# A change to a kernel

A Trainium2 kernel in Tile for eight cores. Each change is traced through the code before it is run; then its result is given, and at the end why.

## The inputs

From the reference program:

~~~python
D_MODEL = 2048
BATCH = 1
SEQ = 512
DEPTH = 1
CHUNK = 64
N_BRANCH = 4
BRANCH_W = D_MODEL // 4
GMLP_BLOCK = 128
GMLP_GROUPS = 4
GMLP_GW = BRANCH_W // GMLP_GROUPS
HEAD_DIM = 64
N_Q_HEADS = BRANCH_W // HEAD_DIM
N_KV_HEADS = 2
Q_PER_KV = N_Q_HEADS // N_KV_HEADS
WINDOW = 128
WIN_CHUNKS = WINDOW // CHUNK
POOL_WINDOWS = (2, 4, 8, 16)
POOL_GROUPS = 4
POOL_GW = BRANCH_W // POOL_GROUPS
POOL_OUT_GW = D_MODEL // POOL_GROUPS
CONV_W = 31
D_FF = -(-8 * D_MODEL // (3 * 256)) * 256
IN_A = 2 * BRANCH_W
IN_B_Q = N_Q_HEADS * HEAD_DIM
IN_B_KV = N_KV_HEADS * HEAD_DIM
IN_B = IN_B_Q + 2 * IN_B_KV
IN_C = BRANCH_W
IN_D = 2 * BRANCH_W
D_IN = IN_A + IN_B + IN_C + IN_D
NEG = float(np.finfo(np.float32).min)
kernel_name = "hybrid_gated_parallel_mixers_chunk_causal"
_drawn_inputs = setup_float32
def setup_float32(seed: int = 0) -> dict:
    key = jax.random.key(0)
    ks = jax.random.split(key, 32)
    L, D = DEPTH, D_MODEL
    def nrm(k, shape, scale):
        return jax.random.normal(k, shape, jnp.float32) * scale
    def gain(k, shape):
        return 1.0 + nrm(k, shape, 0.05)
    return {
        "x": nrm(ks[0], (BATCH, SEQ, D), 1.0),
        "norm_mix_pre": gain(ks[1], (L, D)),
        "norm_mix_post": gain(ks[2], (L, D)),
        "norm_ffn_pre": gain(ks[3], (L, D)),
        "norm_ffn_post": gain(ks[4], (L, D)),
        "w_in": nrm(ks[5], (L, D, D_IN), D ** -0.5),
        "a_vnorm_g": gain(ks[6], (L, BRANCH_W)),
        "a_vnorm_b": nrm(ks[7], (L, BRANCH_W), 0.02),
        "a_w_s": nrm(ks[8], (L, GMLP_GROUPS, GMLP_BLOCK, GMLP_BLOCK), GMLP_BLOCK ** -0.5),
        "a_b_s": gain(ks[9], (L, GMLP_GROUPS, GMLP_BLOCK)),
        "a_w_out": nrm(ks[10], (L, BRANCH_W, D), BRANCH_W ** -0.5),
        "b_sinks": nrm(ks[11], (L, N_Q_HEADS), 0.5),
        "b_w_out": nrm(ks[12], (L, BRANCH_W, D), BRANCH_W ** -0.5),
        "c_w_map": nrm(ks[13], (L, POOL_GROUPS, POOL_GW, POOL_OUT_GW), POOL_GW ** -0.5),
        "c_scale": gain(ks[14], (L, D)),
        "d_w_dw": nrm(ks[15], (L, CONV_W, BRANCH_W), CONV_W ** -0.5),
        "d_b_dw": nrm(ks[16], (L, BRANCH_W), 0.02),
        "d_ln_g": gain(ks[17], (L, BRANCH_W)),
        "d_ln_b": nrm(ks[18], (L, BRANCH_W), 0.02),
        "d_w_out": nrm(ks[19], (L, BRANCH_W, D), BRANCH_W ** -0.5),
        "w_gate": nrm(ks[20], (L, N_BRANCH, D, D), D ** -0.5),
        "b_gate": nrm(ks[21], (L, N_BRANCH, D), 0.02),
        "w_o": nrm(ks[22], (L, D, D), D ** -0.5),
        "w_ffn_in": nrm(ks[23], (L, D, 2 * D_FF), D ** -0.5),
        "w_ffn_out": nrm(ks[24], (L, D_FF, D), D_FF ** -0.5),
    }
def setup_float32(seed=0):
    import zlib
    import numpy as np
    out = dict(_drawn_inputs(seed))
    spreads = {}
    factors = {'a_vnorm_g': 3.343,
     'a_vnorm_b': 8.0,
     'a_b_s': 3.03,
     'b_sinks': 8.0,
     'd_b_dw': 3.766,
     'd_ln_g': 2.732,
     'd_ln_b': 8.0,
     'b_gate': 8.0}
    for name, (base, spread) in spreads.items():
        noise = np.random.default_rng([zlib.crc32(name.encode()), seed]).standard_normal(out[name].shape)
        drawn = base * np.exp(spread * noise) if base else spread * noise
        out[name] = __import__('jax').numpy.asarray(drawn.astype(out[name].dtype))
    for name, factor in factors.items():
        out[name] = (out[name] * factor).astype(out[name].dtype)
    return out
def setup_inputs():
    return {k: jnp.asarray(v).astype(jnp.bfloat16) for k, v in setup_float32(0).items()}
~~~

## The kernel

This version passes the check below.

~~~python
import ml_dtypes
import numpy as np
import concourse.bass as bass
from concourse import mybir
AX = ("core_a", "core_b", "hbm")
G = [list(range(8))]
BF = mybir.dt.bfloat16
F32 = mybir.dt.float32
ACT = mybir.ActivationFunctionType
ALU = mybir.AluOpType
X = mybir.AxisListType.X
D = 2048
KB = 1024
def input_shard_spec():
    last = (None, None, AX)
    return {
        "w_in": last, "w_gate": (None, None, None, AX), "b_gate": last,
        "a_w_out": last, "b_w_out": last, "d_w_out": last, "w_o": last, "w_ffn_out": last,
        "c_scale": (None, AX), "norm_mix_post": (None, AX),
        "norm_ffn_pre": (None, AX), "norm_ffn_post": (None, AX),
    }
def _tables():
    band = np.zeros((8, 128, 4, 64), np.float32)
    for pid in range(8):
        for g, w in enumerate((2, 4, 8, 16)):
            for t in range(64):
                T = pid * 64 + t
                cnt = min(T + 1, w)
                for s in range(T - cnt + 1, T + 1):
                    row = s - pid * 64 if s >= pid * 64 else 64 + s - (pid - 1) * 64
                    band[pid, row, g, t] += 1.0 / cnt
                band[pid, t, g, t] -= 1.0
    par = np.ones((8, 128, 1), np.float32)
    par[0::2, 64:] = 0.0
    mask = np.zeros((8, 1, 4, 64), np.float32)
    mask[0] = -1e30
    return band.astype(ml_dtypes.bfloat16), par, mask.astype(ml_dtypes.bfloat16)
def kernel(tc, ins, outs):
    nc = tc.nc
    out = outs[0]
    I = ins
    pid = nc.sync.partition_id()
    pid_pe = nc.tensor.partition_id()
    band_np, par_np, mask_np = _tables()
    band_d = nc.inline_tensor(band_np)
    par_d = nc.inline_tensor(par_np)
    mask_d = nc.inline_tensor(mask_np)
    id_d = nc.inline_tensor(np.eye(128, dtype=np.float32).astype(ml_dtypes.bfloat16))
    import contextlib
    with contextlib.ExitStack() as st:
        P = st.enter_context(tc.sbuf_pool(name="sb", bufs=1))
        PP = st.enter_context(tc.tile_pool(name="ps", bufs=1, space=bass.MemoryType.PSUM))
        st.enter_context(tc.manual_schedule())
        def T(name, shape, dt, off):
            return P.tile(shape, dt, name=name, tag=name, offset=off)
        class Arena:
            def __init__(self, lo, hi):
                self.o, self.hi = lo, hi
            def __call__(self, name, shape, dt):
                n = int(np.prod(shape[1:])) * (2 if dt == BF else 4)
                t = T(name, shape, dt, self.o)
                self.o += (n + 31) // 32 * 32
                assert self.o <= self.hi, (name, self.o, self.hi)
                return t
        def ps_mm():
            return PP.tile([128, 512], F32, name="mm", tag="mm", bufs=4)
        def ps_mx():
            return PP.tile([128, 512], F32, name="mx", tag="mx", bufs=2)
        def ps_tr32():
            return PP.tile([128, 512], F32, name="tr32", tag="tr", bufs=2)
        def ps_tr():
            return PP.tile([128, 1024], BF, name="tr", tag="tr", bufs=2)
        V, S_, PL, PE, SP = nc.vector, nc.scalar, nc.gpsimd, nc.tensor, nc.sync
        r0 = Arena(0, 45 * KB)
        xt = [r0(f"xt{i}", [128, D], BF) for i in range(2)]
        r0.o = 24 * KB
        w_in = r0("w_in", [128, 16, 416], BF)
        zh = r0("zh", [128, 8, 416], BF)
        hT = T("hT", [128, 16, 256], BF, 45 * KB)
        h1 = T("h1", [128, 2, 16, 128], BF, 53 * KB)
        hx = T("hx", [128, 2, 2, 128], BF, 102 * KB)
        vro = T("vro", [2, 128], BF, 103 * KB + 128)
        gow = T("gow", [128, 2], F32, 103 * KB + 384)
        sto = T("sto", [128, 2], F32, 103 * KB)
        sti = T("sti", [128, 8, 2], F32, 103 * KB + 64)
        wg = T("wg", [128, 4, 16, 256], BF, 61 * KB)
        sg = T("sg", [128, 4, 2, 512], BF, 94 * KB)
        mo1 = T("mo1", [128, 8, 64], BF, 102 * KB)
        mo2 = T("mo2", [128, 8, 64], BF, 103 * KB)
        sq = T("sq", [128, D], BF, 104 * KB)
        mT1 = T("mT1", [128, 8, 8, 64], BF, 104 * KB)
        mT2 = T("mT2", [128, 8, 8, 64], BF, 112 * KB)
        mx = Arena(120 * KB, 144 * KB)
        dg = [T(f"dg{i}", [128, 31, 128], BF, o) for i, o in enumerate((144 * KB, 152 * KB, 160 * KB + 512))]
        prod = T("prod", [128, 31, 64], F32, 178688)
        acc = T("acc", [128, 64], F32, 186624)
        rest = Arena(160 * KB + 512, 191 * KB)
        wo = rest("wo", [128, 16, 256], BF)
        wp = rest("wp", [128, 3, 4, 256], BF)
        yg_off = rest.o
        assert yg_off == 178688, yg_off
        yg = rest("yg", [128, 4, 256], F32)
        x1 = rest("x1", [128, 4, 256], F32)
        wc = rest("wc", [128, 256], BF)
        csc = rest("csc", [128, 256], BF)
        xs = rest("xs", [128, 4, 256], BF)
        ident = rest("ident", [128, 128], BF)
        vr = rest("vr", [16, 128], BF)
        vr2 = rest("vr2", [64, 128], BF)
        vT = rest("vT", [128, 48], F32)
        gpo = rest("gpo", [128, 256], BF)
        gfo = rest("gfo", [128, 256], BF)
        half = rest("half", [128, 2], F32)
        eps = rest("eps", [128, 1], F32)
        fnc = rest("fnc", [1, 16], BF)
        fnf = rest("fnf", [1, 8], F32)
        dmy = rest("dmy", [1, 8], F32)
        sm = rest("sm", [128, 96], F32)
        onr = rest("onr", [1, 128], BF)
        wrm = T("wrm", [128, 512], BF, 111 * KB)
        zsb = T("zsb", [64, 9, 416], BF, 112 * KB)
        dq = [T(f"dq{i}", [128, 128], BF, 110 * KB + 256 * i) for i in range(4)]
        rb = T("rb", [128, 512], BF, 108 * KB)
        aw = mx("aw", [64, 4, 128], BF)
        band = mx("band", [128, 4, 64], BF)
        vg = mx("vg", [128, 512], BF)
        vb = mx("vb", [128, 512], BF)
        snk = mx("snk", [128, 4], BF)
        wdw = mx("wdw", [31, 512], BF)
        par = mx("par", [128, 1], F32)
        mrow = mx("mrow", [1, 256], BF)
        bsr = mx("bsr", [64, 4], BF)
        wdT = mx("wdT", [128, 4, 31], BF)
        kv = mx("kv", [128, 4, 2, 64], BF)
        qb = mx("qb", [128, 4, 2, 64], BF)
        wsT = mx("wsT", [128, 4, 64], BF)
        smc = [0]
        def small(n, name):
            t = sm[:, smc[0]:smc[0] + n]
            smc[0] += n
            assert smc[0] <= 96
            return t
        def rsqrt(dst, src, n, scale, eps):
            V.tensor_scalar(dst, src, scale, eps, ALU.mult, ALU.add)
            PL.tensor_tensor(dst, dst, half[0:dst.shape[0], 0:n], ALU.pow)
        class Exchange:
            def __init__(self, *outs_, n):
                self.cm = tc.collective(replica_groups=G, shared_outs=list(outs_), sems=n)
                self.cc = self.cm.__enter__()
                self.n, self.i = n, 0
            def send(self, *pairs, pat="R p f -> S p R f", kw="repeat"):
                cc, inc, sem = self.cc, 0, self.cc.sems[self.i]
                self.i += 1
                for d, s_ in pairs:
                    inc += cc.remote_dma_broadcast_einops(d, s_, remote_sem=sem, **{kw: pat})
                cc.wait_inc(sem, inc, acquire=[d for d, _ in pairs])
                if self.i == self.n:
                    self.cm.__exit__(None, None, None)
        xin = I["x"]
        w_in_v = I["w_in"][0, :, :].rearrange("(k p) c -> p k c", p=128)
        def load_x(t, c=slice(0, D)):
            SP.dma_start(out=xt[t][:, c], in_=xin[0, t * 128:(t + 1) * 128, c])
        def load_xs(t):
            SP.dma_start(out=xs[:, t:t + 2, :],
                         in_=xin[0, t * 128:(t + 2) * 128, bass.ds(pid * 256, 256)].rearrange("(t p) c -> p t c", p=128))
        def load_win(q):
            SP.dma_start(out=w_in[:, 4 * q:4 * q + 4, :], in_=w_in_v[:, 4 * q:4 * q + 4, :])
        nc.scalar.dma_start(out=ident[:], in_=id_d[:, :])
        nc.scalar.dma_start(out=vr[0:16, :], in_=I["norm_mix_pre"][0, :].rearrange("(k p) -> k p", p=128))
        nc.scalar.dma_start(out=wdw[:], in_=I["d_w_dw"][0, :, :])
        V.memset(wrm[:], 1.0)
        V.memset(dmy[:], 0.0)
        S_.activation(dmy[:], dmy[:], ACT.Sqrt)
        V.memset(half[:], -0.5)
        V.memset(eps[:], 1e-6)
        V.memset(vr2[:], 0.0)
        V.memset(zsb[:, 0, :], 0.0)
        V.memset(onr[:], 1.0)
        PL.memset(qb[:], 0.0)
        exz = Exchange(h1[:], sti[:], zh[:], n=4)
        load_x(0, slice(0, 1024))
        load_x(0, slice(1024, 2048))
        load_win(0)
        load_x(1, slice(0, 1024))
        load_x(1, slice(1024, 2048))
        load_xs(2)
        SP.dma_start(out=vro[:], in_=I["norm_mix_pre"][0, bass.ds(pid * 256, 256)].rearrange("(k p) -> k p", p=128))
        load_win(1)
        load_win(2)
        load_win(3)
        p0 = (pid % 2) * 64
        def load_gate(b, q):
            SP.dma_start(out=wg[:, b, 8 * q:8 * q + 8, :],
                         in_=I["w_gate"][0, b, 1024 * q:1024 * q + 1024, :].rearrange("(k p) c -> p k c", p=128))
        tiny = [
            (vr2[18:26, :], I["b_gate"][0, :, :].rearrange("b (k p) -> (b k) p", p=128)),
            (vr2[16:18, :], I["norm_ffn_pre"][0, :].rearrange("(k p) -> k p", p=128)),
            (vr2[26:30, :], I["d_b_dw"][0, :].rearrange("(k p) -> k p", p=128)),
            (vr2[34:38, :], I["d_ln_g"][0, :].rearrange("(k p) -> k p", p=128)),
            (vr2[38:42, :], I["d_ln_b"][0, :].rearrange("(k p) -> k p", p=128)),
            (aw[:, :, 0:64], I["a_w_s"][0, :, bass.ds(p0, 64), bass.ds(p0, 64)].rearrange("g i j -> i g j")),
            (aw[:, :, 64:128], I["a_w_s"][0, :, bass.ds(p0, 64), 0:64].rearrange("g i j -> i g j")),
            (par[:], par_d[bass.ds(pid, 1), :, :].rearrange("o p c -> (o p) c")),
        ]
        for d, s_ in tiny:
            SP.dma_start(out=d, in_=s_)
        def fence(ap):
            SP.dma_start(out=fnc[0:1, 0:8], in_=ap)
        gT = vT[:, 0:16]
        r4 = small(4, "r4")
        ss4 = small(4, "ss4")
        def sqs(t):
            S_.activation(sq[:], xt[t][:], ACT.Square, accum_out=ss4[:, t:t + 1])
        def ms(t):
            V.tensor_scalar(ss4[:, t:t + 2], ss4[:, t:t + 2], 1.0 / D, 1e-6, ALU.mult, ALU.add)
            S_.activation(ss4[:, t:t + 2], ss4[:, t:t + 2], ACT.Sqrt)
        def rinv(t):
            V.reciprocal(r4[:, t:t + 2], ss4[:, t:t + 2])
            for u in range(t, t + 2):
                V.tensor_scalar(dq[u][:], ident[:], r4[:, u:u + 1], None, ALU.mult)
        def rbc(hf):
            rbp = ps_tr32()
            for t in range(2):
                PE.matmul(rbp[:, t * 128:t * 128 + 128], wrm[:, 0:128], dq[2 * hf + t][:], start=True, stop=True)
            V.tensor_copy(rb[:, hf * 256:hf * 256 + 256], rbp[:, 0:256])
        def hscale(k0, k1):
            hv = hT[:, k0:k1, :]
            V.tensor_tensor(hv, hv, rb[:, 0:256].unsqueeze(1).to_broadcast([128, k1 - k0, 256]), ALU.mult)
        def hscale1(t):
            hv = h1[:, t - 2, :, :]
            V.tensor_tensor(hv, hv, rb[:, t * 128:t * 128 + 128].unsqueeze(1).to_broadcast([128, 16, 128]), ALU.mult)
        def own():
            tr = ps_tr()
            PE.transpose(tr[0:128, 0:2], vro[0:2, :], ident[0:2, 0:2])
            V.tensor_copy(gow[:], tr[:, 0:2])
            tp = ps_tr32()
            for t in range(2):
                for kk in range(2):
                    o = (2 * t + kk) * 128
                    PE.matmul(tp[:, o:o + 128], xs[:, 2 + t, kk * 128:kk * 128 + 128], ident[:], start=True, stop=True)
            return tp
        def own_send(tp):
            for t in range(2):
                V.tensor_tensor(hx[:, t, :, :], tp[:, t * 256:t * 256 + 256].rearrange("p (k t) -> p k t", k=2),
                                gow[:].unsqueeze(2).to_broadcast([128, 2, 128]), ALU.mult)
                S_.activation(sq[:, 0:256], xs[:, 2 + t, :], ACT.Square, accum_out=sto[:, t:t + 1])
                exz.send((h1[:, t, :, :].rearrange("p (r k) t -> p r (k t)", k=2), hx[:, t, :, :].rearrange("p k t -> p (k t)")))
            exz.send((sti[:], sto[:]))
        def xpose(t, mid=None):
            for q in range(4):
                tp = ps_mm()
                for j in range(4):
                    k = q * 4 + j
                    PE.matmul(tp[:, j * 128:(j + 1) * 128], xt[t][:, k * 128:(k + 1) * 128],
                              ident[:], start=True, stop=True)
                if q == 0 and mid:
                    mid()
                V.tensor_tensor(hT[:, q * 4:q * 4 + 4, t * 128:(t + 1) * 128],
                                tp[:].rearrange("p (k t) -> p k t", k=4),
                                gT[:, q * 4:q * 4 + 4].unsqueeze(2).to_broadcast([128, 4, 128]), ALU.mult)
        zps = {}
        def zproj(t, ks=range(16)):
            if 0 in ks:
                zps[t] = ps_mx() if t < 2 else ps_mm()
            zp = zps[t]
            for k in ks:
                PE.matmul(zp[:, 0:416], hT[:, k, t * 128:(t + 1) * 128] if t < 2 else h1[:, t - 2, k, :], w_in[:, k, :], start=(k == 0), stop=(k == 15))
            if 15 not in ks:
                return
            S_.activation(zsb[:, 1 + 2 * t, :], zp[0:64, 0:416], ACT.Identity, scale=r4[0:64, t:t + 1])
            S_.activation(zsb[:, 2 + 2 * t, :], zp[64:128, 0:416], ACT.Identity, scale=r4[64:128, t:t + 1])
        def diag(g, eng, k0=0, k1=31):
            n = k1 - k0
            eng.tensor_tensor(dg[g][:, k0:k1, :], ident[:].unsqueeze(1).to_broadcast([128, n, 128]),
                              wdT[:, g, k0:k1].unsqueeze(2).to_broadcast([128, n, 128]), ALU.mult)
        wps = ps_mx()
        def warm(n):
            for _ in range(n):
                PE.matmul(wps[:], wrm[:, 0:128], wrm[:], start=True, stop=True)
        warm(6)
        def g_prep():
            tr = ps_tr()
            PE.transpose(tr[0:128, 0:16], vr[0:16, :], ident[0:16, 0:16])
            V.tensor_copy(gT, tr[:, 0:16])
        def conv_prep():
            tr = ps_tr()
            for g in range(4):
                PE.transpose(tr[:, g * 32:g * 32 + 31], wdw[:, g * 128:(g + 1) * 128], ident[0:31, 0:31])
            V.tensor_scalar(wdT[:], tr[:, 0:128].rearrange("p (g k) -> p g k", g=4)[:, :, 0:31], 0.5, None, ALU.mult)
            diag(0, PL)
        def vec_prep():
            tr = ps_tr()
            PE.transpose(tr[0:128, 0:64], vr2[0:64, :], ident[0:64, 0:64])
            V.tensor_copy(vT[:, 16:48], tr[:, 16:48])
            V.tensor_scalar(vT[:, 18:26], vT[:, 18:26], 0.5, None, ALU.mult)
            tr = ps_tr()
            for g in range(4):
                PE.transpose(tr[:, g * 64:g * 64 + 64], aw[:, g, :], ident[0:64, 0:64])
            V.tensor_scalar(wsT[:], tr[:, 0:256].rearrange("p (g i) -> p g i", g=4), par[:, 0:1], None, ALU.mult)
        sqs(0)
        sqs(1)
        xpose(0, g_prep)
        conv_prep()
        zproj(0, range(4))
        warm(1)
        xpose(1)
        tp = own()
        zproj(1, range(4))
        zproj(0, range(4, 8))
        own_send(tp)
        SP.dma_start(out=fnf[0:1, 0:2], in_=sto[0:1, 0:2])
        for i in range(4):
            load_gate((0, 2)[i // 2], i % 2)
        load_xs(0)
        for d, s_ in (
            (mrow[:], mask_d[bass.ds(pid, 1), :, :, :].rearrange("o p g t -> (o p) (g t)")),
            (bsr[:], I["a_b_s"][0, :, bass.ds(p0, 64)].rearrange("g i -> i g")),
            (band[:], band_d[bass.ds(pid, 1), :, :, :].rearrange("o p g t -> (o p) g t")),
        ):
            SP.dma_start(out=d, in_=s_)
        SP.dma_start(out=wp[:, 0, :, :], in_=I["a_w_out"][0, :, :].rearrange("(k p) c -> p k c", p=128))
        diag(1, PL)
        ms(0)
        diag(2, V, 0, 12)
        rinv(0)
        diag(2, V, 12, 24)
        zproj(1, range(4, 8))
        zproj(0, range(8, 12))
        zproj(1, range(8, 12))
        zproj(0, range(12, 16))
        zproj(1, range(12, 16))
        rbc(0)
        V.tensor_reduce(ss4[:, 2:4], sti[:].rearrange("p r s -> p s r"), X, ALU.add)
        ms(2)
        hscale(0, 8)
        rinv(2)
        zproj(2)
        hscale(8, 16)
        zproj(3, range(8))
        vec_prep()
        diag(2, V, 24, 31)
        zproj(3, range(8, 16))
        rbc(1)
        hscale1(2)
        hscale1(3)
        S_.activation(dmy[:], dmy[:], ACT.Gelu)
        exz.send((zh[0:64, :, :], zsb[:, 1:9, :]), (zh[64:128, :, :], zsb[:, 0:8, :]), pat="R P S F -> S P R F", kw="rearrange")
        def gate_gen():
            pend = []
            for hf in range(2):
                hs = slice(hf * 256, hf * 256 + 256)
                for b in (0, 2, 1, 3):
                    for ct in range(2):
                        ps = ps_mm()
                        for k in range(16):
                            PE.matmul(ps[:, 0:256], wg[:, b, k, ct * 128:(ct + 1) * 128],
                                      hT[:, k, :] if hf == 0 else h1[:, :, k, :], start=(k == 0), stop=(k == 15))
                            if k == 7 and pend:
                                pend.pop()()
                            if k < 15:
                                yield
                        def ev(ps=ps, b=b, ct=ct, hs=hs):
                            c = 18 + b * 2 + ct
                            S_.activation(sg[:, b, ct, hs], ps[:, 0:256], ACT.Tanh, scale=0.5, bias=vT[:, c:c + 1])
                        pend.append(ev)
                        yield
            while pend:
                pend.pop()()
        gg = gate_gen()
        filled = [0]
        def fill(n=10 ** 6):
            for _ in range(n):
                filled[0] += 1
                if next(gg, "end") == "end":
                    break
        fence(zh[0:1, 0, 0:8])
        SP.dma_start(out=vg[:], in_=I["a_vnorm_g"][0, :].partition_broadcast(128))
        SP.dma_start(out=vb[:], in_=I["a_vnorm_b"][0, :].partition_broadcast(128))
        for i in range(2):
            SP.dma_start(out=snk[64 * i:64 * i + 64, :],
                         in_=I["b_sinks"][0, :].rearrange("(p two) -> two p", two=2)[i, :].partition_broadcast(64))
        for i in range(2):
            load_gate(1, i)
        for i, nm in ((1, "b_w_out"), (2, "d_w_out")):
            SP.dma_start(out=wp[:, i, :, :], in_=I[nm][0, :, :].rearrange("(k p) c -> p k c", p=128))
        SP.dma_start(out=wc[:], in_=I["c_w_map"][0, bass.ds(pid // 2, 1), :, bass.ds((pid % 2) * 256, 256)].rearrange("o p c -> (o p) c"))
        SP.dma_start(out=csc[:], in_=I["c_scale"][0, :].partition_broadcast(128))
        for i in range(2):
            load_gate(3, i)
        wfa = [T(f"wfa{q}", [128, 4, 768], BF, q * 6 * KB) for q in range(4)]
        wfb = [T(f"wfb{q}", [128, 4, 640], BF, 24 * KB + q * 5 * KB) for q in range(4)]
        wf = I["w_ffn_in"]
        def load_cols(dst, q, c0, n, src):
            SP.dma_start(out=dst[q][:, :, c0:c0 + n],
                         in_=wf[0, 512 * q:512 * q + 512, bass.ds(pid * 704 + src, n)].rearrange("(k p) c -> p k c", p=128))
        def load_wfa(i):
            load_cols(wfa, i // 2, 384 * (i % 2), 384, 5632 * (i % 2))
        def load_wfb(q):
            load_cols(wfb, q, 0, 320, 384)
            load_cols(wfb, q, 320, 64, 5632 + 640)
            load_cols(wfb, q, 384, 256, 5632 + 384)
        z = zh[:].rearrange("p r c -> p (r c)")
        fill(34)
        th = mx("th", [128, 512], BF)
        S_.activation(th[:], z[:, 2816:3328], ACT.Tanh, scale=0.5)
        ga = mx("ga", [128, 1024], BF)
        S_.activation(ga[:, 512:1024], z[:, 512:1024], ACT.Gelu)
        S_.activation(ga[0:64, 0:512], z[0:64, 0:512], ACT.Gelu)
        S_.activation(dmy[:], dmy[:], ACT.Exp)
        PL.tensor_copy(kv[:], z[:, 1536:1792].rearrange("p (a d) -> p a d", a=4).unsqueeze(2).to_broadcast([128, 4, 2, 64]))
        tr = ps_tr()
        for p in range(4):
            PE.transpose(tr[:, p * 64:p * 64 + 64], z[0:64, 1024 + p * 128:1152 + p * 128], ident[0:64, 0:64])
        for hh in range(2):
            V.tensor_copy(qb[64 * hh:64 * hh + 64, :, hh, :], tr[64 * hh:64 * hh + 64, 0:256].rearrange("p (g i) -> p g i", g=4))
        cp = ps_mx()
        for g in range(4):
            PE.matmul(cp[:, g * 64:g * 64 + 64], z[:, 1792 + g * 128:1920 + g * 128], band[:, g, :], start=True, stop=True)
        V.scalar_tensor_tensor(th[:], th[:], 1.0, z[:, 2304:2816], ALU.add, ALU.mult)
        fill(3)
        kT = mx("kT", [128, 2, 128], BF)
        tr = ps_tr()
        for v in range(2):
            PE.transpose(tr[:, v * 128:v * 128 + 128], kv[:, v, :, :].rearrange("p a d -> p (a d)"), ident[:])
        V.tensor_copy(kT[:], tr[:, 0:256].rearrange("p (v j) -> p v j", v=2))
        fill(6)
        tr = ps_tr()
        for g in range(4):
            PE.transpose(tr[:, g * 128:g * 128 + 128], th[:, g * 128:(g + 1) * 128], ident[:])
        yT = mx("yT", [128, 4, 128], BF)
        t4 = tr[:, 0:512].rearrange("p (g t) -> p g t", g=4)
        V.tensor_copy(yT[:, :, 0:64], t4[:, :, 64:128])
        V.tensor_copy(yT[:, :, 64:128], t4[:, :, 0:64])
        yw = yT[:, 3, 34:65]
        def taps(a, b):
            w = bass.AP(yw.tensor, yw.offset + a, [yw.ap[0], (1, b - a), (1, 64)])
            PL.tensor_tensor(prod[:, a:b, :], w, wdT[:, 3, a:b].unsqueeze(2).to_broadcast([128, b - a, 64]), ALU.mult)
        taps(16, 31)
        bst = mx("bst", [128, 6], F32)
        V.bn_stats(bst[:], ga[:, 512:1024])
        mv = mx("mv", [128, 2], F32)
        V.bn_aggr(mv[:], bst[:])
        rs = small(1, "rs")
        rsqrt(rs, mv[:, 1:2], 1, 1.0, 1e-5)
        taps(0, 16)
        PL.tensor_tensor(prod[:, 0:15, :], prod[:, 0:15, :], prod[:, 16:31, :], ALU.add)
        fill(2)
        sc = ps_mx()
        for p in range(4):
            PE.matmul(sc[:, p * 128:(p + 1) * 128], qb[:, p, :, :].rearrange("p a d -> p (a d)"), kT[:, p // 2, :], start=(p == 0), stop=False)
        PE.matmul(sc[:].rearrange("p (a j) -> p a j", a=4)[:, :, 64:128], onr[:], mrow[:].rearrange("p (a j) -> p a j", a=4), start=False, stop=True)
        mxx = small(4, "mxx")
        V.tensor_reduce(mxx, sc[:].rearrange("p (a j) -> p a j", a=4), X, ALU.max)
        V.scalar_tensor_tensor(mxx, mxx, 0.125, snk[:], ALU.mult, ALU.max)
        nmx = small(4, "nmx")
        V.tensor_scalar(nmx, mxx, -1.0, None, ALU.mult)
        esk = small(4, "esk")
        V.tensor_tensor(esk, snk[:], nmx, ALU.add)
        sme = small(4, "sme")
        scs = mx("scs", [128, 4, 128], F32)
        for p in range(4):
            S_.activation(scs[:, p, :], sc[:, p * 128:(p + 1) * 128], ACT.Exp, scale=0.125, bias=nmx[:, p:p + 1], accum_out=sme[:, p:p + 1])
        S_.activation(esk, esk, ACT.Exp)
        V.tensor_copy(mo1[:, 4:8, :], cp[:, 0:256].rearrange("p (g t) -> p g t", g=4))
        cvs = mx("cvs", [128, 4, 64], BF)
        bsd = mx("bsd", [64, 6], F32)
        for gp in range(2):
            cvp = ps_mm()
            for g in range(2 * gp, min(2 * gp + 2, 3)):
                o = (g % 2) * 64
                for k in range(31):
                    PE.matmul(cvp[:, o:o + 64], dg[g][:, k, :], yT[:, g, 34 + k:98 + k], start=(k == 0), stop=(k == 30))
            for g in range(2 * gp, min(2 * gp + 2, 3)):
                o = (g % 2) * 64
                S_.activation(cvs[:, g, :], cvp[:, o:o + 64], ACT.Identity, bias=vT[:, 26 + g:27 + g])
        mA = T("mA", [128, 8, 2, 512], BF, 144 * KB)
        exm = Exchange(mT1[:], mT2[:], mA[:], n=3)
        S_.activation(dmy[:], dmy[:], ACT.Silu)
        fill(4)
        vn = mx("vn", [128, 512], BF)
        V.tensor_scalar(vn[:], ga[:, 512:1024], mv[:, 0:1], rs, ALU.subtract, ALU.mult)
        V.tensor_tensor(vn[:], vn[:], vg[:], ALU.mult)
        V.tensor_tensor(vn[:], vn[:], vb[:], ALU.add)
        V.tensor_tensor(sme, sme, esk, ALU.add)
        V.reciprocal(sme, sme)
        pb = mx("pb", [128, 4, 128], BF)
        V.tensor_tensor(pb[:], scs[:], sme.unsqueeze(2).to_broadcast([128, 4, 128]), ALU.mult)
        fill(3)
        sv = ps_mx()
        for g in range(4):
            gs = slice(g * 128, (g + 1) * 128)
            PE.matmul(sv[0:64, gs], wsT[:, g, :], vn[:, gs], start=True, stop=True)
        fill(3)
        tr = ps_tr()
        for p in range(4):
            PE.transpose(tr[:, p * 128:p * 128 + 128], pb[:, p, :], ident[:])
        pT = mx("pT", [128, 4, 128], BF)
        S_.copy(pT[:], tr[:, 0:512].rearrange("p (a j) -> p a j", a=4))
        gm = mx("gm", [64, 512], BF)
        for g in range(4):
            gs = slice(g * 128, (g + 1) * 128)
            V.scalar_tensor_tensor(gm[:, gs], sv[0:64, gs], bsr[:, g:g + 1], ga[0:64, gs], ALU.add, ALU.mult)
        V.tensor_reduce(acc[:], prod[:, 0:16, :].rearrange("p k t -> p t k"), X, ALU.add)
        V.tensor_scalar(cvs[:, 3, :], acc[:], vT[:, 29:30], None, ALU.add)
        fill(7)
        op = ps_mx()
        for v in range(2):
            PE.matmul(op[:, v * 256:(v + 1) * 256], kv[:, 2 + v, :, :].rearrange("p a d -> p (a d)"),
                      pT[:, 2 * v:2 * v + 2, :].rearrange("p a j -> p (a j)"), start=True, stop=True)
        tr = ps_tr()
        for g in range(4):
            PE.transpose(tr[:, g * 64:g * 64 + 64], gm[:, g * 128:(g + 1) * 128], ident[0:64, 0:64])
        V.tensor_copy(mo1[:, 0:4, :], tr[:, 0:256].rearrange("p (g i) -> p g i", g=4))
        exm.send((mT1[:].rearrange("p r b t -> p r (b t)"), mo1[:].rearrange("p b t -> p (b t)")))
        o4 = op[:].rearrange("p (a h q) -> p a h q", a=4, h=2)
        for hh in range(2):
            V.tensor_copy(mo2[64 * hh:64 * hh + 64, 0:4, :], o4[64 * hh:64 * hh + 64, :, hh, :])
        fill(8)
        trd = ps_tr()
        for g in range(4):
            PE.transpose(trd[0:64, g * 128:g * 128 + 128], cvs[:, g, :], ident[:])
        V.bn_stats(bsd[:], trd[0:64, 0:512])
        mvd = mx("mvd", [64, 2], F32)
        V.bn_aggr(mvd[:], bsd[:])
        rd = small(1, "rd")[0:64, :]
        rsqrt(rd, mvd[:, 1:2], 1, 1.0, 1e-5)
        yn = mx("yn", [64, 512], BF)
        V.tensor_scalar(yn[:], trd[0:64, 0:512], mvd[:, 0:1], rd, ALU.subtract, ALU.mult)
        fill(24)
        tr = ps_tr()
        for g in range(4):
            PE.transpose(tr[:, g * 64:g * 64 + 64], yn[:, g * 128:(g + 1) * 128], ident[0:64, 0:64])
        for g in range(4):
            S_.activation(mo2[:, 4 + g, :], tr[:, g * 64:g * 64 + 64], ACT.Silu, scale=vT[:, 34 + g:35 + g], bias=vT[:, 38 + g:39 + g])
        exm.send((mT2[:].rearrange("p r b t -> p r (b t)"), mo2[:].rearrange("p b t -> p (b t)")))
        fence(mo2[0:1, 7, 0:8])
        SP.dma_start(out=wo[:], in_=I["w_o"][0, :, :].rearrange("(k p) c -> p k c", p=128))
        SP.dma_start(out=gpo[:], in_=I["norm_mix_post"][0, :].partition_broadcast(128))
        SP.dma_start(out=gfo[:], in_=I["norm_ffn_post"][0, :].partition_broadcast(128))
        load_wfa(0)
        stt = [T(f"stt{i}", [128, 2, 4], F32, 142 * KB + 512 + 64 * i) for i in range(2)]
        fill(max(0, 138 - filled[0]))
        mo = T("mo", [128, 2, 512], BF, 102 * KB)
        gt = [T(f"gt{i}", [128, 4, 256], BF, 120 * KB + 2048 * i) for i in range(2)]
        scr = T("scr", [128, 2, 256], F32, 124 * KB)
        for t in range(4):
            V.scalar_tensor_tensor(scr[:, 0, :], xs[:, t, :], 1.0, xs[:, t, :], ALU.mult, ALU.mult, accum_out=stt[t // 2][:, t % 2, 3:4])
        V.tensor_tensor(wc[:], wc[:], csc[:], ALU.mult)
        cidx = pid_pe // 2
        def proj(hf):
            hs = slice(hf * 256, hf * 256 + 256)
            rs_ = slice(4 * hf, 4 * hf + 4)
            for pr in range(2):
                for ct in range(2):
                    cs = slice(ct * 128, ct * 128 + 128)
                    ps = ps_mm()
                    for i in range(2):
                        pv = ps[:, i * 256:i * 256 + 256]
                        if pr == 0 and i == 1:
                            PE.matmul(pv, wc[:, cs], mT1[:, rs_, bass.ds(cidx + 4, 1), :].rearrange("p r o t -> p r (o t)"), start=True, stop=True)
                        else:
                            mT_, base, wi = ((mT1, 0, 0), None, (mT2, 0, 1), (mT2, 4, 2))[pr * 2 + i]
                            for k in range(4):
                                PE.matmul(pv, wp[:, wi, k, cs], mT_[:, rs_, base + k, :], start=(k == 0), stop=(k == 3))
                    sgv = sg[:, :, ct, hs].rearrange("p (i two) c -> p two i c", two=2)[:, pr, :, :]
                    V.scalar_tensor_tensor(gt[ct][:, 2 * pr:2 * pr + 2, :], sgv, 1.0, ps[:].rearrange("p (i c) -> p i c", i=2), ALU.add, ALU.mult)
            for ct in range(2):
                V.tensor_tensor(gt[ct][:, 0:2, :], gt[ct][:, 0:2, :], gt[ct][:, 2:4, :], ALU.add)
                V.tensor_tensor(mo[:, ct, hs], gt[ct][:, 0, :], gt[ct][:, 1, :], ALU.add)
        def ag_m(hf):
            hs = slice(hf * 256, hf * 256 + 256)
            (exm, ex3 and ex3[0])[hf].send((mA[:, :, :, hs], mo[:, :, hs]), pat="R p c f -> S p R c f")
        ho = T("ho", [128, 2, 512], BF, 126 * KB)
        h2T = [T(f"h2T{i}", [128, 8, 2, 256], BF, (130 * KB, 104 * KB)[i]) for i in range(2)]
        sta = [T(f"sta{i}", [128, 8, 2, 4], F32, 142 * KB + 512 + 128 + 256 * i) for i in range(2)]
        h2 = T("h2", [128, 2, 256], BF, 128 * KB)
        ex3, ex4, ex5 = [], [], []
        def wo_mm(hf):
            stf, saf = stt[hf], sta[hf]
            for u in range(2):
                t = hf * 2 + u
                ps = ps_mm()
                pv = ps[:, 0:256]
                for k in range(16):
                    PE.matmul(pv, mA[:, k // 2, k % 2, t * 128:(t + 1) * 128], wo[:, k, :], start=(k == 0), stop=(k == 15))
                S_.activation(scr[:, 0, :], pv, ACT.Square, scale=0.5, accum_out=stf[:, u, 0:1])
                V.scalar_tensor_tensor(yg[:, t, :], pv, 0.5, gpo[:], ALU.mult, ALU.mult)
                V.scalar_tensor_tensor(scr[:, 1, :], yg[:, t, :], 1.0, xs[:, t, :], ALU.mult, ALU.mult, accum_out=stf[:, u, 1:2])
                S_.activation(scr[:, 0, :], yg[:, t, :], ACT.Square, accum_out=stf[:, u, 2:3])
            ex3[0].send((saf[:].rearrange("p r u s -> p r (u s)"), stf[:].rearrange("p u s -> p (u s)")))
        def h2_norm(hf):
            saf = sta[hf]
            tot = small(8, "tot")
            V.tensor_reduce(tot, saf[:].rearrange("p r u s -> p (u s) r"), X, ALU.add)
            t2 = tot.rearrange("p (u s) -> p u s", u=2)
            r1 = small(2, "r1")
            rsqrt(r1, t2[:, :, 0], 2, 1.0 / D, 1e-6)
            ssq = small(2, "ssq")
            V.tensor_tensor(ssq, t2[:, :, 2], r1, ALU.mult)
            V.scalar_tensor_tensor(ssq, t2[:, :, 1], 2.0, ssq, ALU.mult, ALU.add)
            V.tensor_tensor(ssq, ssq, r1, ALU.mult)
            V.tensor_tensor(ssq, ssq, t2[:, :, 3], ALU.add)
            V.tensor_scalar(ssq, ssq, 0.0, None, ALU.max)
            r2 = small(2, "r2")
            rsqrt(r2, ssq, 2, 1.0 / D, 1e-6)
            for u in range(2):
                t = hf * 2 + u
                V.scalar_tensor_tensor(x1[:, t, :], yg[:, t, :], r1[:, u:u + 1], xs[:, t, :], ALU.mult, ALU.add)
            for u in range(2):
                V.tensor_scalar(h2[:, u, :], x1[:, hf * 2 + u, :], r2[:, u:u + 1], None, ALU.mult)
        def h2_pose(hf):
            hs = slice(hf * 256, hf * 256 + 256)
            tr = ps_tr()
            for c in range(2):
                for u in range(2):
                    PE.transpose(tr[:, (c * 2 + u) * 128:(c * 2 + u + 1) * 128], h2[:, u, c * 128:(c + 1) * 128], ident[:])
            for c in range(2):
                V.tensor_scalar(ho[:, c, hs], tr[:, c * 256:c * 256 + 256], vT[:, 16 + c:17 + c], None, ALU.mult)
            (ex3, ex4)[hf][0].send((h2T[hf][:], ho[:, :, hs]), pat="R p c f -> S p R c f")
        aA = [T(f"aA{i}", [128, 8, 3, 256], BF, 45 * KB + i * 12 * KB) for i in range(2)]
        aB = [T(f"aB{i}", [128, 8, 2, 256], BF, 69 * KB + i * 8 * KB) for i in range(2)]
        aH = [T(f"aH{i}", [128, 9, 256], BF, 85 * KB + i * 4608) for i in range(2)]
        ao = [T(f"ao{i}", [128, 6, 256], BF, 94 * KB + 3072 * i) for i in range(2)]
        sl_ = [T(f"sil{i}", [128, 256], F32, 100 * KB + 1024 * i) for i in range(2)]
        def ffn_in(hf, js):
            def mm(w, c0):
                ps = ps_mm()
                for k in range(16):
                    PE.matmul(ps[:, 0:256], w[k // 4][:, k % 4, c0:c0 + 128], h2T[hf][:, k // 2, k % 2, :], start=(k == 0), stop=(k == 15))
                return ps
            for j in js:
                si = sl_[j % 2]
                if j < 5:
                    w, g0, u0 = (wfa, j * 128, 384 + j * 128) if j < 3 else (wfb, (j - 3) * 128, 384 + (j - 3) * 128)
                    pg = mm(w, g0)
                    S_.activation(si[:], pg[:, 0:256], ACT.Silu)
                    pu = mm(w, u0)
                    V.tensor_tensor(ao[hf][:, j, :], si[:], pu[:, 0:256], ALU.mult)
                else:
                    pg = mm(wfb, 256)
                    S_.activation(si[64:128, :], pg[0:64, 0:256], ACT.Silu)
                    V.tensor_tensor(ao[hf][64:128, 5, :], si[64:128, :], pg[64:128, 0:256], ALU.mult)
        def ag_a(hf):
            ex4[0].send((aA[hf][:].rearrange("p r c f -> p r (c f)"), ao[hf][:, 0:3, :].rearrange("p c f -> p (c f)")))
        def ag_b(hf):
            ex4[0].send((aH[hf][64:128, 0:8, :], ao[hf][64:128, 5, :]), (aH[hf][0:64, 1:9, :], ao[hf][64:128, 5, :]),
                      (aB[hf][:].rearrange("p r c f -> p r (c f)"), ao[hf][:, 3:5, :].rearrange("p c f -> p (c f)")))
        wfo = T("wfo", [128, 8, 5, 256], BF, 120 * KB)
        wfh = T("wfh", [128, 4, 256], BF, 142 * KB + 512)
        wfo_v = I["w_ffn_out"][0, :, :]
        def load_wfo(rs_):
            for rr in rs_:
                SP.dma_start(out=wfo[:, rr, :, :], in_=wfo_v[rr * 704:rr * 704 + 640, :].rearrange("(j p) c -> p j c", p=128))
        f_ = T("f_", [128, 4, 256], F32, 0)
        fo = T("fo", [128, 4, 256], BF, 4 * KB)
        og = T("og", [128, 4, 8, 256], BF, 6 * KB)
        st4 = T("st4", [128, 4, 8], F32, 22 * KB)
        sa4 = T("sa4", [128, 4, 8, 1], F32, 23 * KB)
        scf = T("scf", [128, 256], F32, 24 * KB)
        pvs = {}
        def ffn_out(t):
            hf, us = t // 2, slice((t % 2) * 128, (t % 2) * 128 + 128)
            ps = ps_mm()
            pv = ps[:, 0:256]
            n = 0
            for j in range(3):
                for rr in range(8):
                    PE.matmul(pv, aA[hf][:, rr, j, us], wfo[:, rr, j, :], start=(n == 0), stop=False)
                    n += 1
            for q in range(4):
                PE.matmul(pv, aH[hf][:, 2 * q + 1, us], wfh[:, q, :], start=False, stop=False)
            for j in range(3, 5):
                for rr in range(8):
                    PE.matmul(pv, aB[hf][:, rr, j - 3, us], wfo[:, rr, j, :], start=False, stop=(j == 4 and rr == 7))
            pvs[t] = pv
        def ffn_ev(t):
            pv = pvs[t]
            S_.activation(scf[:], pv, ACT.Square, accum_out=st4[:, t, 0:1])
            V.tensor_tensor(f_[:, t, :], pv, gfo[:], ALU.mult)
            ex5[0].send((sa4[:, t, :, :], st4[:, t, 0:1]))
        def fin(t):
            ts = slice(t * 128, (t + 1) * 128)
            q3 = small(1, "q3")
            V.tensor_reduce(q3, sa4[:, t, :, 0], X, ALU.add)
            r3 = small(1, "r3")
            if t < 3:
                rsqrt(r3, q3, 1, 1.0 / D, 1e-6)
            else:
                S_.activation(q3, q3, ACT.Sqrt, scale=1.0 / D, bias=eps[:, 0:1])
                V.reciprocal(r3, q3)
            V.scalar_tensor_tensor(fo[:, t, :], f_[:, t, :], r3, x1[:, t, :], ALU.mult, ALU.add)
            if t < 3:
                ex5[0].send((og[:, t, :, :], fo[:, t, :]))
                step = 128 if t < 2 else 32
                for p in range(0, 128, step):
                    SP.dma_start(out=out[0, t * 128 + p:t * 128 + p + step, :].rearrange("p (r c) -> p r c", r=8),
                                 in_=og[p:p + step, t, :, :])
                return
            for p in range(0, 128, 32):
                ex5[0].send((og[p:p + 32, t, :, :], fo[p:p + 32, t, :]))
                SP.dma_start(out=out[0, t * 128 + p:t * 128 + p + 32, :].rearrange("p (r c) -> p r c", r=8),
                             in_=og[p:p + 32, t, :, :])
        proj(0)
        ag_m(0)
        ex3.append(Exchange(mA[:, :, :, 256:512], sta[0][:], h2T[0][:], sta[1][:], n=4))
        fence(mo[0:1, 1, 0:8])
        for i in range(1, 6):
            load_wfa(i)
        fill(45)
        wo_mm(0)
        SP.dma_start(out=fnf[0:1, 0:4], in_=sta[0][0:1, 0, 0, :])
        for i in range(6, 8):
            load_wfa(i)
        fill(24)
        h2_norm(0)
        fill(24)
        h2_pose(0)
        fence(h2T[0][0:1, 0, 0, 0:8])
        load_wfb(0)
        load_wfb(1)
        fill()
        proj(1)
        ag_m(1)
        fence(mA[0:1, 0, 0, 256:264])
        load_wfb(2)
        load_wfb(3)
        ffn_in(0, (0, 1))
        wo_mm(1)
        ex4.append(Exchange(h2T[1][:], aA[0][:], aH[0][:], aB[0][:], aA[1][:], aH[1][:], aB[1][:], n=5))
        h2_norm(1)
        load_wfo(range(8))
        for q in range(2):
            SP.dma_start(out=wfh[64 * q:64 * q + 64, :, :],
                         in_=wfo_v.rearrange("(r two x) c -> two x r c", two=2, x=704)[q, 640:704, :, :])
        ffn_in(0, (2, 5))
        h2_pose(1)
        ag_a(0)
        ffn_in(0, (3, 4))
        ag_b(0)
        ffn_in(1, (0, 1, 2))
        ag_a(1)
        ffn_in(1, (5, 3, 4))
        ag_b(1)
        ex5.append(Exchange(sa4[:], og[:], n=11))
        ffn_out(0)
        ffn_ev(0)
        for t in range(1, 4):
            if t == 3:
                S_.activation(dmy[:], dmy[:], ACT.Sqrt)
            ffn_out(t)
            fin(t - 1)
            ffn_ev(t)
        fin(3)
~~~

## The check

Each version is built for the chip and then run in the instruction-level simulator with its race detector on. The run must end, and the outputs must be finite and agree with the reference within bounds. A version can fail by a data race, a semaphore race, a deadlock, NaN or inf, wrong values, a read of memory that it has not written, or a refusal by the build. The simulator fills memory that was never written with NaN and refuses most reads of bytes that still belong to an earlier tile. Tile gives a tile its slot at its first write; tiles of one tag take their slots in the order in which the code first writes them, while other ready work may be reordered; a deadlock over slots is found when the kernel is built.

## Change 1, to the kernel above

~~~diff
--- before.py
+++ after.py
@@ -91,9 +91,9 @@
         mT1 = T("mT1", [128, 8, 8, 64], BF, 104 * KB)
         mT2 = T("mT2", [128, 8, 8, 64], BF, 112 * KB)
         mx = Arena(120 * KB, 144 * KB)
-        dg = [T(f"dg{i}", [128, 31, 128], BF, o) for i, o in enumerate((144 * KB, 152 * KB, 160 * KB + 512))]
-        prod = T("prod", [128, 31, 64], F32, 178688)
-        acc = T("acc", [128, 64], F32, 186624)
+        dg = [T(f"dg{i}", [128, 31, 128], BF, o) for i, o in enumerate((144 * KB, 152 * KB))]
+        prod = {g: T(f"prod{g}", [128, 31, 64], F32, o) for g, o in ((2, 160 * KB + 512), (3, 178688))}
+        acc = {g: T(f"acc{g}", [128, 64], F32, o) for g, o in ((2, 160 * KB + 8448), (3, 186624))}
         rest = Arena(160 * KB + 512, 191 * KB)
         wo = rest("wo", [128, 16, 256], BF)
         wp = rest("wp", [128, 3, 4, 256], BF)
@@ -321,9 +321,7 @@
         SP.dma_start(out=wp[:, 0, :, :], in_=I["a_w_out"][0, :, :].rearrange("(k p) c -> p k c", p=128))
         diag(1, PL)
         ms(0)
-        diag(2, V, 0, 12)
         rinv(0)
-        diag(2, V, 12, 24)
         zproj(1, range(4, 8))
         zproj(0, range(8, 12))
         zproj(1, range(8, 12))
@@ -338,7 +336,6 @@
         hscale(8, 16)
         zproj(3, range(8))
         vec_prep()
-        diag(2, V, 24, 31)
         zproj(3, range(8, 16))
         rbc(1)
         hscale1(2)
@@ -400,7 +397,7 @@
             load_cols(wfb, q, 320, 64, 5632 + 640)
             load_cols(wfb, q, 384, 256, 5632 + 384)
         z = zh[:].rearrange("p r c -> p (r c)")
-        fill(34)
+        fill(33)
         th = mx("th", [128, 512], BF)
         S_.activation(th[:], z[:, 2816:3328], ACT.Tanh, scale=0.5)
         ga = mx("ga", [128, 1024], BF)
@@ -431,19 +428,22 @@
         t4 = tr[:, 0:512].rearrange("p (g t) -> p g t", g=4)
         V.tensor_copy(yT[:, :, 0:64], t4[:, :, 64:128])
         V.tensor_copy(yT[:, :, 64:128], t4[:, :, 0:64])
-        yw = yT[:, 3, 34:65]
-        def taps(a, b):
-            w = bass.AP(yw.tensor, yw.offset + a, [yw.ap[0], (1, b - a), (1, 64)])
-            PL.tensor_tensor(prod[:, a:b, :], w, wdT[:, 3, a:b].unsqueeze(2).to_broadcast([128, b - a, 64]), ALU.mult)
-        taps(16, 31)
+        def taps(eng, g, a, b):
+            w = yT[:, g, 34 + a:35 + a]
+            w = bass.AP(w.tensor, w.offset, [w.ap[0], (1, b - a), (1, 64)])
+            eng.tensor_tensor(prod[g][:, a:b, :], w, wdT[:, g, a:b].unsqueeze(2).to_broadcast([128, b - a, 64]), ALU.mult)
+        def tap_sum(g, n):
+            V.tensor_reduce(acc[g][:], prod[g][:, 0:n, :].rearrange("p k t -> p t k"), X, ALU.add)
+            V.tensor_scalar(cvs[:, g, :], acc[g][:], vT[:, 26 + g:27 + g], None, ALU.add)
+        taps(PL, 3, 16, 31)
         bst = mx("bst", [128, 6], F32)
         V.bn_stats(bst[:], ga[:, 512:1024])
         mv = mx("mv", [128, 2], F32)
         V.bn_aggr(mv[:], bst[:])
         rs = small(1, "rs")
         rsqrt(rs, mv[:, 1:2], 1, 1.0, 1e-5)
-        taps(0, 16)
-        PL.tensor_tensor(prod[:, 0:15, :], prod[:, 0:15, :], prod[:, 16:31, :], ALU.add)
+        taps(PL, 3, 0, 16)
+        taps(PL, 2, 0, 16)
         fill(2)
         sc = ps_mx()
         for p in range(4):
@@ -464,15 +464,13 @@
         V.tensor_copy(mo1[:, 4:8, :], cp[:, 0:256].rearrange("p (g t) -> p g t", g=4))
         cvs = mx("cvs", [128, 4, 64], BF)
         bsd = mx("bsd", [64, 6], F32)
-        for gp in range(2):
-            cvp = ps_mm()
-            for g in range(2 * gp, min(2 * gp + 2, 3)):
-                o = (g % 2) * 64
-                for k in range(31):
-                    PE.matmul(cvp[:, o:o + 64], dg[g][:, k, :], yT[:, g, 34 + k:98 + k], start=(k == 0), stop=(k == 30))
-            for g in range(2 * gp, min(2 * gp + 2, 3)):
-                o = (g % 2) * 64
-                S_.activation(cvs[:, g, :], cvp[:, o:o + 64], ACT.Identity, bias=vT[:, 26 + g:27 + g])
+        cvp = ps_mm()
+        for g in range(2):
+            o = g * 64
+            for k in range(31):
+                PE.matmul(cvp[:, o:o + 64], dg[g][:, k, :], yT[:, g, 34 + k:98 + k], start=(k == 0), stop=(k == 30))
+        for g in range(2):
+            S_.activation(cvs[:, g, :], cvp[:, g * 64:g * 64 + 64], ACT.Identity, bias=vT[:, 26 + g:27 + g])
         mA = T("mA", [128, 8, 2, 512], BF, 144 * KB)
         exm = Exchange(mT1[:], mT2[:], mA[:], n=3)
         S_.activation(dmy[:], dmy[:], ACT.Silu)
@@ -485,6 +483,8 @@
         V.reciprocal(sme, sme)
         pb = mx("pb", [128, 4, 128], BF)
         V.tensor_tensor(pb[:], scs[:], sme.unsqueeze(2).to_broadcast([128, 4, 128]), ALU.mult)
+        taps(V, 2, 16, 31)
+        PL.tensor_tensor(prod[2][:, 0:15, :], prod[2][:, 0:15, :], prod[2][:, 16:31, :], ALU.add)
         fill(3)
         sv = ps_mx()
         for g in range(4):
@@ -500,8 +500,7 @@
         for g in range(4):
             gs = slice(g * 128, (g + 1) * 128)
             V.scalar_tensor_tensor(gm[:, gs], sv[0:64, gs], bsr[:, g:g + 1], ga[0:64, gs], ALU.add, ALU.mult)
-        V.tensor_reduce(acc[:], prod[:, 0:16, :].rearrange("p k t -> p t k"), X, ALU.add)
-        V.tensor_scalar(cvs[:, 3, :], acc[:], vT[:, 29:30], None, ALU.add)
+        tap_sum(3, 31)
         fill(7)
         op = ps_mx()
         for v in range(2):
@@ -510,12 +509,13 @@
         tr = ps_tr()
         for g in range(4):
             PE.transpose(tr[:, g * 64:g * 64 + 64], gm[:, g * 128:(g + 1) * 128], ident[0:64, 0:64])
-        V.tensor_copy(mo1[:, 0:4, :], tr[:, 0:256].rearrange("p (g i) -> p g i", g=4))
+        S_.copy(mo1[:, 0:4, :], tr[:, 0:256].rearrange("p (g i) -> p g i", g=4))
         exm.send((mT1[:].rearrange("p r b t -> p r (b t)"), mo1[:].rearrange("p b t -> p (b t)")))
         o4 = op[:].rearrange("p (a h q) -> p a h q", a=4, h=2)
         for hh in range(2):
-            V.tensor_copy(mo2[64 * hh:64 * hh + 64, 0:4, :], o4[64 * hh:64 * hh + 64, :, hh, :])
-        fill(8)
+            S_.copy(mo2[64 * hh:64 * hh + 64, 0:4, :], o4[64 * hh:64 * hh + 64, :, hh, :])
+        tap_sum(2, 16)
+        fill(30)
         trd = ps_tr()
         for g in range(4):
             PE.transpose(trd[0:64, g * 128:g * 128 + 128], cvs[:, g, :], ident[:])
@@ -539,7 +539,7 @@
         SP.dma_start(out=gfo[:], in_=I["norm_ffn_post"][0, :].partition_broadcast(128))
         load_wfa(0)
         stt = [T(f"stt{i}", [128, 2, 4], F32, 142 * KB + 512 + 64 * i) for i in range(2)]
-        fill(max(0, 138 - filled[0]))
+        fill(max(0, 146 - filled[0]))
         mo = T("mo", [128, 2, 512], BF, 102 * KB)
         gt = [T(f"gt{i}", [128, 4, 256], BF, 120 * KB + 2048 * i) for i in range(2)]
         scr = T("scr", [128, 2, 256], F32, 124 * KB)
~~~

### Trace

**Step 1. Hunks.**
- (1) `dg` goes to two tiles. `prod` and `acc` become dicts with keys 2 and 3, with new tiles `prod2` and `acc2` where `dg[2]` was.
- (2, 3) The three `diag(2, V, …)` calls go.
- (4) `fill(34)` becomes `fill(33)`.
- (5) `taps` takes an engine and a group, `tap_sum` is new, and group 3's fold on `PL` is replaced by `taps(PL, 2, 0, 16)`.
- (6) The conv loop uses one `mm` bank for groups 0 and 1.
- (7) `taps(V, 2, 16, 31)` and a `PL` fold of `prod[2]` are added.
- (8) `tap_sum(3, 31)` replaces the old sum.
- (9) The copies to `mo1[:, 0:4]` and `mo2[…, 0:4]` move to `S_`; `tap_sum(2, 16)` is added and `fill(8)` becomes `fill(30)`.
- (10) The target 138 becomes 146.

**Step 2. Do the new tiles overlap live bytes?** In bytes, `prod2` starts at 163840+512 = 164352 and takes 31·64·4 = 7936, ending at 172288. `acc2` starts at 163840+8448 = 172288 and ends at 172544. `wo` spans 164352 to 164352+8192 = 172544, and `wp` begins exactly there. `wp[:, 0]` is loaded early, but `acc2` stops one byte short of it. `prod3` and `acc3` keep the old addresses, 178688 to 186624 and on to 186880, under `yg` and `x1`, with `wc` starting at 186880. Nothing printed writes 164352..172544 before `taps(PL, 2, 0, 16)`. The `wo` load is written after `fence(mo2[0:1, 7, 0:8])`, which follows `tap_sum(2, 16)`, so every accessor of `prod2` and `acc2` precedes it in the code and the tile release covers it.

**Step 3. Is anything still reading `dg[2]`?** The remaining uses are `diag(0, PL)`, `diag(1, PL)` and `for g in range(2)` with `dg[g]`. Index 2 is gone everywhere. `mA` at 144 KB ends at 160 KB and, of the tiles written before it, covers only `dg0` and `dg1`, whose last reader is the conv loop above `exm`.

**Step 4. Tap arithmetic, group 3.** `taps(PL, 3, 16, 31)` and `taps(PL, 3, 0, 16)` write rows 0..30. The fold is removed; could the sum now miss rows 16..30? `tap_sum(3, 31)` reduces `prod[3][:, 0:31, :]`, so all 31 products count once. The bias is `vT[:, 29:30]`, as before.

**Step 5. Tap arithmetic, group 2.** `PL` writes rows 0..15 and `V` writes 16..30. The fold adds 16..30 to 0..14 and leaves row 15. `tap_sum(2, 16)` reduces rows 0..15, so all 31 products count once. The bias is `vT[:, 28:29]`, which comes from `vr2` row 28, the third row of `d_b_dw`. The factor 0.5 sits in `wdT` for all groups, since `V.tensor_scalar(wdT[:], …, 0.5, …)` writes the four.

**Step 6. The hand-built window.** `yT[:, g, 34 + a:35 + a]` has offset g·128+34+a within the row. For g=2, a=16, the last element is 256+34+30+63 = 383, the end of group 2's 128 columns. For a=0, the first is 256+34 = 290. The matmul used columns 34+k to 98+k, the same window. Later dims step inside the partition, as the Trainium skill's SBUF page requires.

**Step 7. Legality and names.** `V.tensor_tensor` has two bf16 SBUF inputs starting at partition 0 and an fp32 SBUF output, so no quadrant mismatch arises. `PL` touches only SBUF. `acc` is fp32, so the reduction does not accumulate in low precision. `tap_sum` names `cvs`, assigned at `cvs = mx(...)` before both calls, and resolves it at call time.

**Step 8. Ordering across V and PL.** `PL` runs its tap product, then the fold, which waits for `V`'s rows 16..30. `V`'s product comes after `pb` and waits on nothing from the fold. `tap_sum(2, 16)` waits for the fold. Could this close a cycle? Each edge points backward in the code and the schedule is manual, so no cycle forms. The Trainium skill's GPSIMD page warns about Pool reading another core's partitions; here each partition reads its own, and Tile generates the waits for the rest.

**Step 9. One conv bank.** Groups 0 and 1 use columns 0:64 and 64:128 of one bank, each run k=0..30 in turn. The second `start=True` clears bits but not data, as the PSUM page states, and group 0 has finished. Both `S_` reads follow both groups. `cvs` has four writers: `S_` for 0 and 1, `V` for 3 and then 2. All stand before the transposes into `trd`.

**Step 10. Moved copies.** `S_.copy` reads a bf16 `tr` and an fp32 `op` from PSUM and writes SBUF bf16; ScalarE may read PSUM at any dtype. `o4[64:128, …]` goes to `mo2[64:128, …]`, the same partitions. Both tiles keep their single PE writer earlier in the code, and both sends follow the copies.

**Step 11. Fill counts and `mm` slots.** Each gate group takes 16 yields. The last half-0 group is the eighth; its evacuation pops at k=7 of the ninth, call 136. The new sum is 33+3+6+2+4+3+3+7+30+24 = 115, and `fill(31)` reaches 146, above 136, so `sg` half 0 is written before `proj(0)`.

At 146 the ninth group is complete with `ev` still in `pend` (popped at 152), and the tenth is open. Two of four `mm` banks are held across `proj(0)`, which takes four. Does the third starve? Under a strict rotation it would need the ninth group's bank, whose `ev` is written after `proj(0)`. At the old count, 34+3+6+2+4+3+3+7+8+24 = 94, then 138: the ninth group was open, and the fourth `proj` tile would have needed its bank under that rotation. The version passes, so slots come from a free pool. The third tile then takes the first's bank after `V.scalar_tensor_tensor` into `gt`, which needs only `sg` half 0.

**Step 12. Later counts.** `fill(45)` gives 191: twelfth group open, eleventh popped at 184, so `wo_mm(0)` finds three banks. Then 215 and 239, with no `mm` tile but the gate groups' own taken between them. `fill()` drains the rest. `h1`, read by half 1, is not overwritten until `ex4`.

**Step 13. Forecast.** No fault was followed to an end. The riskiest access is the `wo` load over `prod2` and `acc2`, closed by `tap_sum(2, 16)` standing before the `mo2` fence; next is the `mm` pool with two banks held across `proj(0)`, closed by the free-pool argument of step 11. The version is expected to pass.

Verdict before the run: it passes the check (chance of passing: 86 in 100).

### Result

The version passed the check.

## Why change 1 passed

A near version deadlocked:

~~~text
concourse.bass_interp.DeadlockException: Deadlock detected!
Tile acc_132 (needed by I-654, InstTensorReduce from kernel.py::436) is waiting for a slot of tag 'acc' (without tag= or offset=, a tile's tag is its name) of pool 'sb' (bufs=1); live tiles on the bytes of that tag's free slots: wc_137.
If tiles on the same bytes must be live at the same time, give one of them other bytes, for example with offset= or a larger ring window.
Core 0, ins I-655, InstTensorScalarPtr from kernel.py::437 deadlocked waiting for instruction I-654, InstTensorReduce from kernel.py::436 to complete in instruction I-655
[cut]
~~~

From that version to this one:

~~~diff
--- before.py
+++ after.py
@@ -94,5 +94,5 @@
         dg = [T(f"dg{i}", [128, 31, 128], BF, o) for i, o in enumerate((144 * KB, 152 * KB))]
         prod = {g: T(f"prod{g}", [128, 31, 64], F32, o) for g, o in ((2, 160 * KB + 512), (3, 178688))}
-        acc = T("acc", [128, 2, 64], F32, 186624)
+        acc = {g: T(f"acc{g}", [128, 64], F32, o) for g, o in ((2, 160 * KB + 8448), (3, 186624))}
         rest = Arena(160 * KB + 512, 191 * KB)
         wo = rest("wo", [128, 16, 256], BF)
@@ -434,6 +434,6 @@
             eng.tensor_tensor(prod[g][:, a:b, :], w, wdT[:, g, a:b].unsqueeze(2).to_broadcast([128, b - a, 64]), ALU.mult)
         def tap_sum(g, n):
-            V.tensor_reduce(acc[:, g - 2, :], prod[g][:, 0:n, :].rearrange("p k t -> p t k"), X, ALU.add)
-            V.tensor_scalar(cvs[:, g, :], acc[:, g - 2, :], vT[:, 26 + g:27 + g], None, ALU.add)
+            V.tensor_reduce(acc[g][:], prod[g][:, 0:n, :].rearrange("p k t -> p t k"), X, ALU.add)
+            V.tensor_scalar(cvs[:, g, :], acc[g][:], vT[:, 26 + g:27 + g], None, ALU.add)
         taps(PL, 3, 16, 31)
         bst = mx("bst", [128, 6], F32)
~~~

The tightest place is the space for the sums. `wc` starts at 178688 + 4096 + 4096 = 186880, after `yg` and `x1`. It is loaded by `SP.dma_start(out=wc[:], …)` well before `tap_sum` and read in `proj(0)` well after it, so its bytes are taken while the sums are made.

The near version's `acc = T("acc", [128, 2, 64], F32, 186624)` needs 512 bytes and ends at 187136, which puts 256 bytes inside `wc`. The message says exactly this: `acc_132`, needed by I-654, waits for a slot and the live tile on its bytes is `wc_137`. `wc` is freed only after readers that stand behind I-654, including the `V` multiply `V.tensor_tensor(wc[:], wc[:], csc[:], ALU.mult)`, so the build deadlocks and no program exists.

The passing lines split the sums. `acc[3]` holds 256 bytes, 186624 to 186880, and stops where `wc` starts. `acc[2]` sits at 172288 to 172544, after `prod[2]` and up to the start of `wp`, on bytes of `wo`, whose load is written after both sums. The original kernel's single `[128, 64]` tile also stopped at 186880.

The deciding rule, from the message: a tile gets no slot while another live tile holds its bytes.

On a chip. No chip run of this version is shown, and a pass in the simulator leaves that open.

The trace in hindsight. The forecast was right. Step 2 decided it: `acc3` runs "on to 186880" with "`wc` starting at 186880", and `acc2` ends at 172544 where `wp` begins. Those sums recount exactly. One detail of step 1 is false: the old `dg[2]` took 31·128·2 = 7936 bytes, 164352 to 172288, so only `prod2` lies where it was, and `acc2` starts where it ended. Step 2 gives the right addresses, and nothing rested on the slip. Step 8's argument that every edge points backward covers data waits only. The near version's code order was the same and it still deadlocked over a slot, so for the scratch tiles step 2 alone covers that risk. Step 11 took free-pool slots in part from the old kernel's pass; the new pass agrees, at 115 + 31 = 146 with two `mm` banks held. Step 13 ranked the `wo` load riskiest, although the boundary at `wc` was the one a near version crossed.

To carry over. When a scratch tile at a fixed offset gains a second group, add up its end in bytes and compare it with the next tile already loaded and still to be read; an overlap with such a tile deadlocks in the build when one of its readers depends on the scratch tile's first write, or stands behind that write on the same engine under the manual schedule.
